# A change to a kernel

A Trainium2 kernel in Tile for eight cores. Each change is traced through the code before it is run; then its result is given, and at the end why.

## The inputs

From the reference program:

~~~python
D_MODEL = 1024
BATCH = 1
SEQ = 512
DEPTH = 1
CHUNK = 64
HEAD_DIM = 64
SWA_Q_HEADS = 8
SWA_KV_HEADS = 2
SWA_WINDOW = 128
SWA_WIN_CHUNKS = SWA_WINDOW // CHUNK
FOX_HEADS = 8
FOX_BLOCK = 128
MEM_LEN = 256
MEM_HEADS = 4
MEM_HEAD_DIM = D_MODEL // MEM_HEADS
D_FF = 2816
N_BRANCH = 2
ROPE_THETA = 10000.0
LN_EPS = 1e-5
NEG_INF = -1e30
ALPHA = (2.0 * DEPTH) ** 0.25
BETA = (8.0 * DEPTH) ** -0.25
SWA_Q = SWA_Q_HEADS * HEAD_DIM
SWA_KV = SWA_KV_HEADS * HEAD_DIM
FOX_W = FOX_HEADS * HEAD_DIM
IN_SIZES = (SWA_Q, SWA_KV, SWA_KV, FOX_W, FOX_W, FOX_W, FOX_HEADS, N_BRANCH * D_MODEL)
kernel_name = "hybrid_swa_sink_fox_macaron_deepnorm_layer"
~~~

The reference program's inputs, by name, type and shape, before any split over the cores:

~~~text
x: bfloat16 [1, 512, 1024]
mem: bfloat16 [1, 256, 1024]
ffn1_w_gate: bfloat16 [1, 1024, 2816]
ffn1_w_up: bfloat16 [1, 1024, 2816]
ffn1_w_down: bfloat16 [1, 2816, 1024]
ln1_g: bfloat16 [1, 1024]
ln1_b: bfloat16 [1, 1024]
mix_w_in: bfloat16 [1, 1024, 4360]
mix_b_gate: bfloat16 [1, 2, 1024]
mix_b_forget: bfloat16 [1, 8]
swa_sinks: bfloat16 [1, 8]
mix_w_branch_swa: bfloat16 [1, 512, 1024]
mix_w_branch_fox: bfloat16 [1, 512, 1024]
mix_w_out: bfloat16 [1, 1024, 1024]
ln2_g: bfloat16 [1, 1024]
ln2_b: bfloat16 [1, 1024]
mem_w_q: bfloat16 [1, 1024, 1024]
mem_w_k: bfloat16 [1, 1024, 1024]
mem_w_v: bfloat16 [1, 1024, 1024]
mem_w_o: bfloat16 [1, 1024, 1024]
ln3_g: bfloat16 [1, 1024]
ln3_b: bfloat16 [1, 1024]
ffn2_w_gate: bfloat16 [1, 1024, 2816]
ffn2_w_up: bfloat16 [1, 1024, 2816]
ffn2_w_down: bfloat16 [1, 2816, 1024]
ln4_g: bfloat16 [1, 1024]
ln4_b: bfloat16 [1, 1024]
~~~

## The kernel

This version passes the check below. Parts that the changes do not touch are left out, as marked.

~~~python
import numpy as np
import ml_dtypes
import concourse.bass as bass
import concourse.tile as tile
from concourse import mybir
BF = mybir.dt.bfloat16
F32 = mybir.dt.float32
ACT = mybir.ActivationFunctionType
ALU = mybir.AluOpType
AX = mybir.AxisListType
GROUP = [list(range(8))]
CORES = ("core_a", "core_b", "hbm")
ALPHA = 2.0 ** 0.25
EPS = 1e-5
NEG = -1e30
SYNC = mybir.DependencyInfo(mybir.DependencyClass.Sync, mybir.DependencyReason.DATA)
LN_SET, EXP_SET, SILU_SET = "natural_log_exp_and_others", "exp_and_others", "silu_and_others"
def input_shard_spec():
    return {
        "ffn1_w_gate": (None, None, CORES),
        "ffn1_w_up": (None, None, CORES),
        "ffn1_w_down": (None, CORES, None),
        "ffn2_w_gate": (None, None, CORES),
        "ffn2_w_up": (None, None, CORES),
        "ffn2_w_down": (None, CORES, None),
        "mem_w_k": (None, None, CORES),
        "mem_w_v": (None, None, CORES),
    }
def _constants():
    bf = ml_dtypes.bfloat16
    pos = np.arange(512, dtype=np.float64)
    inv = 10000.0 ** (-np.arange(32, dtype=np.float64) / 32)
    ang = pos[None, :] * np.tile(inv, 2)[:, None]
    rope = np.tile(np.stack([np.cos(ang), np.sin(ang)], axis=1), (2, 1, 1)).astype(bf)
    ident = np.eye(128)
    rot = np.zeros((128, 128))
    for m in range(128):
        if m % 64 < 32:
            rot[m + 32, m] = -1.0
        else:
            rot[m - 32, m] = 1.0
    causal = np.where(np.arange(128)[None, :] <= np.arange(128)[:, None], 0.0, NEG)
    q, k = np.arange(128)[:, None] // 64, np.arange(192)[None, :] // 64 - 1
    band = np.where((k <= q) & (k >= q - 1), 0.0, NEG)
    first = np.where(band[:, 64:] == 0.0, 0.0, NEG)
    res = []
    for a in (ALPHA, 2 * ALPHA):
        h = np.float64(bf(a))
        res += [ident * h, ident * np.float64(bf(a - h))]
    mats = np.concatenate([ident, rot, causal, band, first] + res, axis=1).astype(bf)
    pick = np.zeros((8, 40, 128))
    for c in range(8):
        pick[c, c::32, :] = -8.0
    return rope, mats, pick.astype(bf)
def kernel(tc, ins, outs):
    nc = tc.nc
    out = outs[0]
    pid = nc.partition_id()
    rope_np, mats_np, pick_np = _constants()
    rope_d = nc.inline_tensor(rope_np, name="rope_table")
    mats_d = nc.inline_tensor(mats_np, name="mats_table")
    pick_d = nc.inline_tensor(pick_np, name="pick_table")
    V, S, T, G = nc.vector, nc.scalar, nc.tensor, nc.gpsimd
    def after(dma, inst):
        tc.add_manual_dep(dma.ins, inst.ins.name, SYNC, reason="keep the DMA queues short")
    E = mybir.EngineType
    with tc.sbuf_pool(name="sb", bufs=1) as sb, tc.psum_pool(name="ps", bufs=1) as ps, \
            tc.manual_schedule(engines={E.PE, E.Activation, E.DVE, E.SP}):
        def bank(name="pb", dt=F32, cols=512):
            return ps.tile([128, cols], dt, tag="pb", bufs=8, name=name)
        xx = sb.tile([128, 2, 4, 1024], BF, tag="xx", name="xx")
        xtok = xx[:, 0]
        mats = sb.tile([128, mats_np.shape[1]], BF, name="mats")
        def load_x(t):
            nc.sync.dma_start(out=xtok[:, t, :], in_=ins["x"][0, t * 128:(t + 1) * 128, :])
        S.dma_start(out=mats[:, 0:128], in_=mats_d[:, 0:128])
        load_x(0)
        load_x(1)
        ident, rotm, causal = mats[:, 0:128], mats[:, 128:256], mats[:, 256:384]
        band, first = mats[:, 384:576], mats[:, 576:704]
        alpha1 = [mats[:, 704 + 128 * i:832 + 128 * i] for i in range(2)]
        alpha2 = [mats[:, 960 + 128 * i:1088 + 128 * i] for i in range(2)]
        def load_ffn(n, between=lambda: None):
            wg = sb.tile([128, 8, 352], BF, tag="wg", name=f"wg{n}")
            wu = sb.tile([128, 8, 352], BF, tag="wu", name=f"wu{n}")
            wd = sb.tile([128, 3, 1024], BF, tag="wd", name=f"wd{n}")
            for hf in range(2):
                for w, k in ((wg, "gate"), (wu, "up")):
                    nc.sync.dma_start(out=w[:, 4 * hf:4 * hf + 4, :], in_=ins[f"ffn{n}_w_{k}"][0].rearrange("(k p) f -> p k f", p=128)[:, 4 * hf:4 * hf + 4, :])
                if hf == 0:
                    between()
            d = ins[f"ffn{n}_w_down"]
            nc.sync.dma_start(out=wd[:, 0:2, :], in_=d[0, 0:256, :].rearrange("(k p) f -> p k f", p=128))
            nc.sync.dma_start(out=wd[0:96, 2, :], in_=d[0, 256:352, :])
            return wg, wu, wd
        def load_x_rest():
            load_x(2)
            load_x(3)
        wg1, wu1, wd1 = load_ffn(1, load_x_rest)
        vrow = sb.tile([80, 128], BF, name="vrow")
        NV = ["ln1_g", "ln1_b", "ln2_g", "ln2_b", "ln3_g", "ln3_b", "ln4_g", "ln4_b"]
        for i, n in enumerate(NV):
            G.dma_start(out=vrow[8 * i:8 * i + 8, :], in_=ins[n][0].rearrange("(k p) -> k p", p=128))
        bfor = sb.tile([8, 1], BF, name="bfor")
        G.dma_start(out=bfor[:], in_=ins["mix_b_forget"].rearrange("o h -> h o"))
        for i in range(2):
            G.dma_start(out=vrow[64 + i:65 + i, :], in_=ins["mix_b_gate"][0, i].rearrange("(k p) -> k p", p=128)[bass.ds(pid, 1), :])
        sinkb = sb.tile([128, 1], BF, name="sinkb")
        G.dma_start(out=sinkb[:], in_=ins["swa_sinks"][0:1, bass.ds(pid, 1)].partition_broadcast(128))
        pick = sb.tile([40, 128], BF, name="pick")
        G.dma_start(out=pick[:], in_=pick_d[bass.ds(pid, 1), :, :].rearrange("o h m -> h (o m)"))
        w_in = ins["mix_w_in"][0].rearrange("(k p) f -> p k f", p=128)
        wmix = sb.tile([128, 8, 3, 2, 64], BF, name="wmix")
        kvh = (pid >> 2) * 64
        for j, cols in enumerate(((768 + 64 * pid, 1280 + 64 * pid), (64 * pid, 512 + kvh), (1792 + 64 * pid, 640 + kvh))):
            for b in range(2):
                nc.sync.dma_start(out=wmix[:, :, j, b, :], in_=w_in[:, :, bass.ds(cols[b], 64)])
        wfor = sb.tile([128, 8, 8], BF, name="wfor")
        nc.sync.dma_start(out=wfor[:], in_=w_in[:, :, 2304:2312])
        nc.sync.dma_start(out=mats[:, 128:], in_=mats_d[:, 128:])
        rope = sb.tile([128, 2, 512], BF, name="rope")
        memtok = sb.tile([128, 2, 1024], BF, tag="memtok", name="memtok")
        nc.sync.dma_start(out=memtok[:], in_=ins["mem"][0].rearrange("(m p) d -> p m d", p=128))
        memw = sb.tile([128, 2, 8, 128], BF, tag="memw", name="memw")
        for i, k in enumerate(("mem_w_k", "mem_w_v")):
            nc.sync.dma_start(out=memw[:, i], in_=ins[k][0].rearrange("(p k) f -> p k f", k=8))
        wgt = sb.tile([128, 8, 2, 128], BF, name="wgt")
        memT = sb.tile([128, 8, 256], BF, tag="memT", name="memT")
        wbr = sb.tile([128, 8, 1024], BF, name="wbr")
        wbr_fox = ins["mix_w_branch_fox"][0].rearrange("(h p) f -> p h f", p=64)
        nc.sync.dma_start(out=wbr[0:64, 0:4], in_=wbr_fox[:, 0:4])
        nc.sync.dma_start(out=rope[:], in_=rope_d[:, :, :])
        wbr_swa = ins["mix_w_branch_swa"][0].rearrange("(h p) f -> p h f", p=64)
        warm = sb.tile([128, 512], BF, name="warm")
        V.memset(warm[:], 0.0)
        ones = sb.tile([128, 128], BF, name="ones")
        V.memset(ones[:], 1.0 / 1024)
        one8 = sb.tile([8, 1], F32, name="one8")
        V.memset(one8[:], 1.0)
        eps1 = sb.tile([128, 1], F32, name="eps1")
        V.memset(eps1[:], EPS)
        eps4 = sb.tile([128, 1], F32, name="eps4")
        V.memset(eps4[:], 4 * EPS)
        psb = sb.tile([128, 4, 256], BF, name="psb")
        G.memset(psb[:], 0.0)
        fsend = sb.tile([40, 68], BF, name="fsend")
        G.memset(fsend[:], 0.0)
        pp = sb.tile([40, 8], BF, name="pp")
        G.memset(pp[:], 0.0)
        vf1 = sb.tile([128, 4, 65], BF, name="vf1")
        vs1 = sb.tile([128, 4, 65], BF, name="vs1")
        vsp = sb.tile([128, 4, 65], BF, name="vsp")
# ... lines 153 to 155 left out
        def spin(n):
            p = bank("pw")
            for i in range(n):
                T.matmul(p[:], warm[:, 0:128], warm[:], start=True, stop=True)
        S.preload_act_table_set(SILU_SET)
        spin(5)
        xT = xx[:, 1].rearrange("p a b -> p (a b)").rearrange("p (k t) -> p k t", k=8)
        def transpose_x(t, pk):
            for k in range(8):
                T.transpose(pk[k // 4][:, k % 4 * 128:k % 4 * 128 + 128], xtok[:, t, k * 128:(k + 1) * 128], ident)
            S.copy(xT[:, 0:4, t * 128:(t + 1) * 128], pk[0][:, 0:512].rearrange("p (k t) -> p k t", k=4))
            V.tensor_copy(xT[:, 4:8, t * 128:(t + 1) * 128], pk[1][:, 0:512].rearrange("p (k t) -> p k t", k=4))
        for t in range(2):
            transpose_x(t, [bank("xtp", BF), bank("xtp", BF)])
        xlate = [bank("xtp", BF, 1024) for _ in range(2)]
        xown = sb.tile([128, 8, 64], BF, name="xown")
        def late_x(t):
            transpose_x(t, [xlate[i][:, 512 * (t - 2):512 * (t - 1)] for i in range(2)])
        def ffn_hidden(xin, wg, wu, n, early):
            h = sb.tile([128, 3, 512], BF, tag="h", name=f"h{n}")
            w2 = (wg, wu)
            pa, pb = bank("pga"), bank("pgb")
            acc = [[bank("pgu") for i in range(2)] for f in range(2)]
            def part(f, i, kk, t0=0, t1=512):
                for k in kk:
                    T.matmul(acc[f][i][:, t0:t1], w2[i][:, k, f * 128:f * 128 + 128], xin(k, t0, t1), start=k == 0 and t0 == 0, stop=k == 7, skip_group_check=True)
            def part64(kk, t0=0, t1=512):
                for k in kk:
                    for i in range(2):
                        T.matmul(pa[64 * i:64 * i + 64, t0:t1], w2[i][:, k, 256:320], xin(k, t0, t1), start=k == 0 and t0 == 0, stop=k == 7, skip_group_check=True)
            def part32(kk):
                for k in kk:
                    for j in range(2):
                        for i in range(2):
                            r = 64 * j + 32 * i
                            T.matmul(pb[r:r + 32, 0:256], w2[i][:, k, 320:352], xin(k, 256 * j, 256 * j + 256), start=k == 0, stop=k == 7, tile_position=(0, r))
            def silu():
                return sb.tile([128, 512], F32, tag="silu", bufs=2, name="silu")
            def glu(f):
                s = silu()
                S.activation(s[:], acc[f][0][:], ACT.Silu)
                V.scalar_tensor_tensor(out=h[:, f, :], in0=s[:], scalar=0.5, in1=acc[f][1][:], op0=ALU.mult, op1=ALU.mult)
            early(part, part64, part32)
            kk = range(4, 8)
            part64(kk)
            part32(kk)
            s = silu()
            S.activation(s[64:128, :], pa[0:64, :], ACT.Silu)
            V.scalar_tensor_tensor(out=h[0:64, 2, :], in0=s[64:128, :], scalar=0.5, in1=pa[64:128, :], op0=ALU.mult, op1=ALU.mult)
            s = silu()
            for j in range(2):
                g, u = slice(64 * j, 64 * j + 32), slice(64 * j + 32, 64 * j + 64)
                S.activation(s[u, 0:256], pb[g, 0:256], ACT.Silu)
                V.scalar_tensor_tensor(out=h[64:96, 2, 256 * j:256 * j + 256], in0=s[u, 0:256], scalar=0.5, in1=pb[u, 0:256], op0=ALU.mult, op1=ALU.mult)
            for f in range(2):
                for i in range(2):
                    part(f, i, kk)
                glu(f)
            S.preload_act_table_set(LN_SET)
            return h
        FT = [128, 128, 96]
        FORDER = [0, 2, 1]
        PIECES = [(0, 4), (4, 6), (6, 7), (7, 8)]
        def ffn_down(h, wd, n):
            send = [sb.tile([128, 8, (b - a) * 64], BF, tag=f"ys{i}", name=f"ys{i}") for i, (a, b) in enumerate(PIECES)]
            recv = [sb.tile([128, 8, (b - a) * 64], BF, tag=f"yr{i}", name=f"yr{i}") for i, (a, b) in enumerate(PIECES)]
            for i, (a, b) in enumerate(PIECES):
                banks = {}
                stagger = FORDER[:2] if i == 0 else []
                for dt in range(a, b) if i == 0 else ():
                    banks[dt] = bank("pd")
                    for f in stagger:
                        w = FT[f]
                        T.matmul(banks[dt][:], wd[0:w, f, dt * 128:(dt + 1) * 128], h[0:w, f, :], start=f == 0, stop=False)
                for dt in range(a, b):
                    dst = send[i][:, :, (dt - a) * 64:(dt - a + 1) * 64]
                    view = lambda p: p.rearrange("p (s t) -> p s t", t=64)
                    if dt < 7:
                        p = banks[dt] if i == 0 else bank("pd")
                        for f in FORDER[len(stagger):]:
                            w = FT[f]
                            T.matmul(p[:], wd[0:w, f, dt * 128:(dt + 1) * 128], h[0:w, f, :], start=f == 0, stop=f == 1)
                        if dt % 2:
                            S.copy(dst, view(p[:]))
                        else:
                            V.tensor_copy(dst, view(p[:]))
                    else:
                        for c in range(2):
                            p = bank("pd")
                            for f in FORDER:
                                w = FT[f]
                                T.matmul(p[:, 0:256], wd[0:w, f, dt * 128:(dt + 1) * 128], h[0:w, f, 256 * c:256 * c + 256], start=f == 0, stop=f == 1)
                            if c:
                                fin = V.tensor_copy(dst[:, 4:8], view(p[:, 0:256]))
                            else:
                                S.copy(dst[:, 0:4], view(p[:, 0:256]))
            with tc.collective(replica_groups=GROUP, shared_outs=[y[:] for y in recv], sems=len(PIECES)) as cc:
                for i in range(len(PIECES)):
                    inc = cc.remote_dma_broadcast_einops(recv[i][:], send[i][:], remote_sem=cc.sems[i], rearrange="R p S f -> S p R f")
                    cc.wait_inc(cc.sems[i], inc, acquire=[recv[i][:]])
            return recv, fin
        THIRDS = [(0, 2), (2, 4), (4, 8)]
        def layer_norm(parts, zpart, vi, eps, name, pieces, on_piece=lambda a, b, x: None, fill=lambda: spin(8), act_fill=lambda: None, vec_fill=lambda: None):
            z = sb.tile([128, 8, 64], F32, tag="z", name="z")
            zb = sb.tile([128, 8, 2, 64], BF, tag="zb", name="zb")
            pst, pmean = bank("pst"), bank("pmean")
            src = []
            for i, (a, b) in enumerate(parts):
# ... lines 264 to 266 left out
                if b == 8:
                    V.tensor_tensor(out=zb[:, a:b, 1, :], in0=zb[:, a:b, 0, :], in1=zb[:, a:b, 0, :], op=ALU.mult)
                else:
                    S.activation(zb[:, a:b, 1, :], zb[:, a:b, 0, :], ACT.Square)
            for a, b in parts:
                for k in range(a, b):
                    T.matmul(pmean[:, 0:64], ones[:], zb[:, k, 0, :], start=k == 0, stop=k == 7)
                    T.matmul(pst[:, 0:128], ones[:], zb[:, k].rearrange("p a t -> p (a t)"), start=k == 0, stop=k == 7)
            fill()
            msq = sb.tile([128, 64], F32, tag="msq", name="msq")
            S.activation(msq[:], pmean[:, 0:64], ACT.Square)
            act_fill()
            mean = sb.tile([128, 64], F32, tag="mean", name="mean")
            V.tensor_copy(mean[:], pst[:, 0:64])
            xo = sb.tile([128, 8, 64], BF, name=name)
            u = sb.tile([128, 8, 64], BF, tag="lnu", name="lnu")
            var = sb.tile([128, 64], F32, tag="var", name="var")
            V.tensor_tensor(out=var[:], in0=pst[:, 64:128], in1=msq[:], op=ALU.subtract)
            V.tensor_scalar(out=var[:], in0=var[:], scalar1=0.0, scalar2=None, op0=ALU.max)
            rstd = sb.tile([128, 64], F32, tag="rstd", name="rstd")
            S.activation(rstd[:], var[:], ACT.Ln, bias=eps[:])
            S.activation(rstd[:], rstd[:], ACT.Exp, scale=-0.5)
            def rep(t, n):
                return t[:].unsqueeze(1).to_broadcast([128, n, 64])
            def center(a, b):
                for c, d, p in src:
                    e, f = max(a, c), min(b, d)
                    if e < f:
                        V.tensor_tensor(out=z[:, e:f], in0=p[:, e - c:f - c], in1=rep(mean, f - e), op=ALU.subtract)
                        yield
            def gain(a, b):
                V.tensor_tensor(out=z[:, a:b], in0=z[:, a:b], in1=vrep[:, vi, a:b], op=ALU.mult)
            def scale(a, b):
                V.tensor_tensor(out=u[:, a:b], in0=z[:, a:b], in1=rep(rstd, b - a), op=ALU.mult)
            def shift(a, b):
                fin = V.tensor_tensor(out=xo[:, a:b], in0=u[:, a:b], in1=vrep[:, vi + 1, a:b], op=ALU.add)
                on_piece(a, b, xo)
                return fin
            def chain(a, b):
                yield from center(a, b)
                for f in (gain, scale, shift):
                    last = f(a, b)
                    yield last
            first, *others = [chain(*p) for p in pieces]
            for n, fin in enumerate(first):
                if n == 1:
                    vec_fill()
            lead, tail = others if len(others) == 2 else (iter(()), others[0])
            for fin in lead:
                next(tail, None)
            for fin in tail:
                pass
            return xo, fin
        def ffn_residual(xres, recv):
            banks = {}
            for a, b in PIECES:
                banks[a] = bank("pr")
                for i in range(2):
                    T.matmul(banks[a][:, 0:(b - a) * 64], alpha1[i], xres[:, a:b].rearrange("p a t -> p (a t)"), start=i == 0, stop=False)
            def zpart(a, b):
                p = banks[a][:, 0:(b - a) * 64]
                y = recv[PIECES.index((a, b))]
                for r in range(8):
                    T.matmul(p, ident, y[:, r, :], start=False, stop=r == 7)
                return p
            return zpart
        def gather(cc, xg, xo):
            for (a, b), sem, g in zip(THIRDS, cc.sems, xg):
                inc = cc.remote_dma_broadcast_einops(g.rearrange("p r a t -> p r (a t)"), xo[:, a:b].rearrange("p a t -> p (a t)"),
                                                     remote_sem=sem, repeat="R p f -> S p R f")
                cc.wait_inc(sem, inc, acquire=[g])
        def gathered(name):
            g = sb.tile([128, 8 * 8 * 64], BF, tag="xg", name=name)
            views = [g[:, 512 * a:512 * b].rearrange("p (r a t) -> p r a t", r=8, a=b - a) for a, b in THIRDS]
            def rows(k, t0=0, t1=512):
                i = [a <= k < b for a, b in THIRDS].index(True)
                return views[i][:, t0 // 64:t1 // 64, k - THIRDS[i][0], :]
            def core(k, r):
                i = [a <= k < b for a, b in THIRDS].index(True)
                return views[i][:, r, k - THIRDS[i][0], :]
            return g, views, rows, core
        def vectors():
            vp = bank("vp", BF)
            T.transpose(vp[:, 0:66], vrow[0:66, :], ident[0:66, 0:66])
            vec = sb.tile([128, 66], F32, name="vec")
            V.tensor_copy(vec[:], vp[:, 0:66])
            bgh = sb.tile([128, 2], F32, name="bgh")
            V.tensor_scalar(out=bgh[:], in0=vec[:, 64:66], scalar1=0.5, scalar2=None, op0=ALU.mult)
            vrep = sb.tile([128, 8, 8, 64], BF, name="vrep")
            for i in range(8):
                G.tensor_copy(vrep[:, i], vec[:, 8 * i:8 * i + 8].unsqueeze(2).to_broadcast([128, 8, 64]))
            sink = sb.tile([128, 1], F32, name="sink")
            V.tensor_copy(sink[:], sinkb[:])
            nsink = sb.tile([128, 1], F32, name="nsink")
            V.tensor_scalar(out=nsink[:], in0=sinkb[:], scalar1=-1.0, scalar2=None, op0=ALU.mult)
            bfor32 = sb.tile([8, 1], F32, name="bfor32")
            V.tensor_copy(bfor32[:], bfor[:])
            return vec, bgh, vrep, sink, nsink, bfor32
        def early1(part, part64, part32):
            kk = range(4)
            def both(t0, t1):
                for i in range(2):
                    for f in range(2):
                        part(f, i, kk, t0, t1)
            both(0, 256)
            late_x(2)
            part64(kk, 0, 256)
            late_x(3)
            V.tensor_copy(xown[:], xT[:, :, bass.ds(pid * 64, 64)])
            both(256, 384)
            both(384, 512)
            part64(kk, 256, 512)
            part32(kk)
        h1 = ffn_hidden(lambda k, t0, t1: xT[:, k, t0:t1], wg1, wu1, 1, early1)
        vec, bgh, vrep, sink, nsink, bfor32 = vectors()
        yrecv, y_last = ffn_down(h1, wd1, 1)
        for i in range(2):
            d = nc.sync.dma_start(out=wgt[:, :, i, :], in_=w_in[:, :, bass.ds(2312 + 1024 * i + 128 * pid, 128)])
            if not i:
                after(d, y_last)
        nc.sync.dma_start(out=wbr[0:64, 4:8], in_=wbr_fox[:, 4:8])
        nc.sync.dma_start(out=wbr[64:128, 0:2], in_=wbr_swa[:, 0:2])
        kvs = sb.tile([128, 512], BF, name="kvs")
        memb = {}
        def memory_transposes():
            for k in range(0, 8, 2):
                p = memb[k] = bank("mtp", BF)
                for kk in range(2):
                    for m in range(2):
                        T.transpose(p[:, (2 * kk + m) * 128:(2 * kk + m + 1) * 128], memtok[:, m, bass.ds(k + kk, 128, 8)], ident)
        def memory_copy(e, k):
            e(memT[:, k:k + 2, :].rearrange("p a m -> p (a m)"), memb[k][:])
        resid1 = ffn_residual(xown, yrecv)
        x1, x1_last = layer_norm(PIECES, resid1, 0, eps1, "x1", THIRDS, fill=memory_transposes,
                                 act_fill=lambda: memory_copy(S.copy, 0), vec_fill=lambda: memory_copy(V.tensor_copy, 2))
        memory_copy(S.copy, 4)
        memory_copy(S.copy, 6)
        pkv, pv2 = bank("pkv"), bank("pv2")
        for k in range(8):
            T.matmul(pkv[:, 0:256], memw[:, 0, k, :], memT[:, k, :], start=k == 0, stop=k == 7)
            for m in range(2):
                T.matmul(pv2[:, m * 128:(m + 1) * 128], memT[:, k, m * 128:(m + 1) * 128], memw[:, 1, k, :], start=k == 0 and m == 0, stop=k == 7, skip_group_check=True)
        S.copy(kvs[:, 0:256], pkv[:, 0:256])
        kvs_last = V.tensor_copy(kvs[:, 256:512], pv2[:, 0:256])
        x1g, x1v, x1r, x1c = gathered("x1g")
        fg = sb.tile([40, 8, 68], BF, name="fg")
        kvm = sb.tile([128, 8, 512], BF, name="kvm")
        with tc.collective(replica_groups=GROUP, shared_outs=[x1g[:], fg[:], kvm[:]], sems=5) as cc:
            gather(cc, x1v, x1)
            lo, hi = slice(0, 64), slice(64, 128)
            pB, pQ, pK = bank("pB"), bank("pQ"), bank("pK")
            def project(p, j, kk):
                for k in kk:
                    T.matmul(p[:], wmix[:, k, j].rearrange("p a d -> p (a d)"), x1r(k), start=k == 0, stop=k == 7)
            def project_fox(kk):
                for k in kk:
                    T.matmul(pQ[lo, :], wmix[:, k, 0, 0, :], x1r(k), start=k == 0, stop=k == 7)
                    T.matmul(pK[hi, :], wmix[:, k, 0, 1, :], x1r(k), start=k == 0, stop=k == 7)
            def values(kk):
                for k in kk:
                    for r in range(8):
                        T.matmul(pV[64 * (r % 2):64 * (r % 2) + 64, r // 2 * 128:r // 2 * 128 + 128], x1c(k, r), wmix[:, k, 2].rearrange("p a d -> p (a d)"),
                                 start=k == 0 and r < 2, stop=k == 7, skip_group_check=True)
            project_fox(range(2))
            project(pB, 1, range(2))
            pf = bank("pf")
            for k in range(8):
                T.matmul(pf[0:8, 0:64], wfor[:, k, :], x1[:, k, :], start=k == 0, stop=k == 7)
            fz = sb.tile([8, 64], F32, name="fz")
            fa = sb.tile([8, 64], F32, name="fa")
            S.activation(fa[:], pf[0:8, 0:64], ACT.Abs, bias=bfor32[:])
            S.activation(fa[:], fa[:], ACT.Exp, scale=-1.0)
            S.activation(fa[:], fa[:], ACT.Ln, bias=1.0)
            V.tensor_scalar(out=fz[:], in0=pf[0:8, 0:64], scalar1=bfor32[:], scalar2=None, op0=ALU.add)
            fl = sb.tile([8, 64], F32, name="fl")
            V.scalar_tensor_tensor(out=fl[:], in0=fz[:], scalar=0.0, in1=fa[:], op0=ALU.min, op1=ALU.subtract)
            V.tensor_tensor_scan(out=fz[:], data0=one8[:].to_broadcast([8, 64]), data1=fl[:], initial=0.0, op0=ALU.mult, op1=ALU.add)
            V.tensor_copy(fsend[0:8, 0:64], fz[:])
            V.tensor_tensor(out=fsend[32:40, 0:64], in0=fz[:], in1=fsend[0:8, 0:64], op=ALU.subtract)
            fsend_last = V.tensor_tensor(out=fsend[0:8, 64:65], in0=fz[:, 63:64], in1=fsend[0:8, 63:64], op=ALU.subtract)
            S.preload_act_table_set(EXP_SET)
            pc, prot, pV = bank("pc"), bank("prot"), bank("pV")
            project_fox(range(2, 4))
            project(pB, 1, range(2, 4))
            values(range(2))
            inc = cc.remote_dma_broadcast_einops(fg[:], fsend[:], remote_sem=cc.sems[3], repeat="R p f -> S p R f")
            cc.wait_inc(cc.sems[3], inc, acquire=[fg[:]])
            inc = cc.remote_dma_broadcast_einops(kvm[:], kvs[:], remote_sem=cc.sems[4], repeat="R p f -> S p R f")
            cc.wait_inc(cc.sems[4], inc, acquire=[kvm[:]])
        project_fox(range(4, 8))
        project(pB, 1, range(4, 8))
        qf = sb.tile([64, 512], BF, name="qf")
        kf = sb.tile([64, 512], BF, name="kf")
        S.copy(qf[:], pQ[lo, :])
        S.copy(kf[:], pK[hi, :])
        tot = sb.tile([8, 8], F32, name="tot")
        V.tensor_tensor(out=tot[:], in0=fg[0:8, :, 63], in1=fg[0:8, :, 64], op=ALU.add)
        pre = sb.tile([8, 9], F32, name="pre")
        V.tensor_tensor_scan(out=pre[:, 1:9], data0=one8[:].to_broadcast([8, 8]), data1=tot[:], initial=0.0, op0=ALU.mult, op1=ALU.add)
        V.tensor_copy(pp[0:8, 1:8], pre[:, 1:8])
        V.tensor_tensor(out=pp[32:40, 1:8], in0=pre[:, 1:8], in1=pp[0:8, 1:8], op=ALU.subtract)
        braw = sb.tile([128, 512], BF, name="braw")
# ... lines 469 to 472 left out
        ra = sb.tile([128, 512], F32, tag="silu", bufs=2, name="ra")
        V.tensor_tensor(out=ra[:], in0=pB[:], in1=rope[:, 0, :], op=ALU.mult)
        crep = sb.tile([128, 512], F32, tag="crep", name="crep")
        crep_last = S.copy(crep[:], pc[:])
        wout = sb.tile([128, 8, 1024], BF, tag="xx", name="wout")
        src = ins["mix_w_out"][0].rearrange("(k p) f -> p k f", p=128)
        after(nc.sync.dma_start(out=wbr[64:128, 2:8], in_=wbr_swa[:, 2:8]), fsend_last)
        after(nc.sync.dma_start(out=wout[:, 0:4], in_=src[:, 0:4]), crep_last)
        wqo = sb.tile([128, 2, 8, 1024], BF, name="wqo")
        wq_src, wo_src = [ins[n][0].rearrange("(k p) f -> p k f", p=128) for n in ("mem_w_q", "mem_w_o")]
        def softmax(i, pscore, cols, n, mask, nm, init, dst):
            tt = sb.tile([128, 512], F32, tag="tt", bufs=4, name="tt")
            V.tensor_tensor_reduce(out=tt[:, 0:n], in0=pscore[:, cols:cols + n], in1=mask, scale=-0.125, scalar=init, op0=ALU.add, op1=ALU.min, accum_out=nm[:, i:i + 1])
            S.activation(dst, tt[:, 0:n], ACT.Exp, scale=-1.0, bias=nm[:, i:i + 1])
        nmf = sb.tile([128, 4], F32, name="nmf")
        pj = [sb.tile([128, 128 * (i + 1)], BF, name=f"pj{i}") for i in range(4)]
        def fox_scores(i):
            p = bank("psf")
            qi = slice(128 * i, 128 * i + 128)
            if i:
                T.matmul(p[:, 0:128 * i], qf[:, qi], kf[:, 0:128 * i], start=True, stop=True)
            T.matmul(p[:, qi], qf[:, qi], kf[:, qi], start=True, stop=False)
            T.matmul(p[:, qi], ident, causal, start=False, stop=True)
            return p
        def fox_exp(i, p):
            n = 128 * (i + 1)
            softmax(i, p, 0, n, crep[:, 0:n], nmf, 3e38, pj[i][:])
        def fox_transpose(p, i, c):
            for t in range(i + 1):
                T.transpose(p[:, c + 128 * t:c + 128 * t + 128], pj[i][:, 128 * t:128 * t + 128], ident)
        def fox_values(i, p, ptj):
            for t in range(i + 1):
                T.matmul(p[:, i % 2, 0, :], ptj[:, 128 * t:128 * t + 128], vf1[:, t, :], start=t == 0, stop=t == i)
        def swa_transpose(h, p):
            for i in (2 * h, 2 * h + 1):
                for b in range(2):
                    T.transpose(p[:, 256 * (i % 2) + 128 * b:256 * (i % 2) + 128 * b + 128], psb[:, i, 128 * b:128 * b + 128], ident)
        def swa_values(i, p, ptj):
            c = 256 * (i % 2)
            for b, v in enumerate((vsp[:, max(i - 1, 0), :], vs1[:, i, :])):
                T.matmul(p[:, i % 2, 1, :], ptj[:, c + 128 * b:c + 128 * b + 128], v, start=b == 0, stop=b == 1)
        ot = sb.tile([128, 512], BF, name="ot")
        osb = sb.tile([128, 4, 2, 64], BF, name="osb")
        inv = sb.tile([128, 2, 2, 2], F32, name="inv")
        def normalise(p, h):
            V.reciprocal(inv[:, h], p[:, :, :, 64])
            V.tensor_tensor(out=osb[:, 2 * h:2 * h + 2].rearrange("p i j d -> p (i j) d"), in0=p[:, :, :, 0:64].rearrange("p i j d -> p (i j) d"),
                            in1=inv[:, h].rearrange("p i j -> p (i j)").unsqueeze(2).to_broadcast([128, 4, 64]), op=ALU.mult)
        def features(h):
            p = bank("pot", BF)
            for i in range(2):
                T.transpose(p[:, 128 * i:128 * i + 128], osb[:, 2 * h + i].rearrange("p j d -> p (j d)"), ident)
            return V.tensor_copy(ot[:, 256 * h:256 * h + 256], p[:, 0:256])
        gsend = sb.tile([128, 2, 8, 64], BF, tag="memtok", name="gsend")
        def gate_matmuls(p, b, kk):
            for k in kk:
                T.matmul(p[:], wgt[:, k, b, :], x1r(k), start=k == 0, stop=k == 7)
        rb = sb.tile([128, 512], F32, tag="silu", bufs=2, name="rb")
        qr = sb.tile([64, 512], BF, name="qr")
        kr = sb.tile([64, 512], BF, name="kr")
# ... lines 533 to 539 left out
        V.tensor_tensor(out=rb[:], in0=prot[:], in1=rope[:, 1, :], op=ALU.mult)
        G.tensor_tensor(out=qr[:], in0=ra[lo, :], in1=rb[lo, :], op=ALU.add)
# ... lines 542 to 544 left out
        after(nc.sync.dma_start(out=wout[:, 4:8], in_=src[:, 4:8]), kr_last)
        values(range(2, 8))
        pv4 = pV[:].rearrange("p (t d) -> p t d", t=4)
        nms = sb.tile([128, 4], F32, name="nms")
# ... lines 549 to 558 left out
        t32 = sb.tile([128, 896], BF, name="t32")
        t10 = sb.tile([128, 384], BF, name="t10")
        u0 = sb.tile([128, 512], BF, name="u0")
        u1 = sb.tile([128, 512], BF, name="u1")
# ... lines 563 to 601 left out
        gr = sb.tile([128, 2, 8, 64], BF, tag="memT", name="gr")
        oh = sb.tile([128, 8, 64], BF, name="oh")
        with tc.collective(replica_groups=GROUP, shared_outs=[gr[:], oh[:]], sems=3) as cc:
            for i, (dst, src) in enumerate(((gr[:, 0], gsend[:, 0]), (oh[:], ot[:].rearrange("p (s t) -> p s t", s=8)), (gr[:, 1], gsend[:, 1]))):
                inc = cc.remote_dma_broadcast_einops(dst, src, remote_sem=cc.sems[i], rearrange="R p S f -> S p R f")
                cc.wait_inc(cc.sems[i], inc, acquire=[dst])
        m1 = sb.tile([128, 8, 64], F32, tag="silu", bufs=2, name="m1")
        m2 = sb.tile([128, 8, 64], F32, tag="silu", bufs=2, name="m2")
        mT = sb.tile([128, 8, 64], BF, name="mT")
# ... lines 611 to 618 left out
        def gated(c, b, m):
            sl = slice(4 * c, 4 * c + 4)
            V.scalar_tensor_tensor(out=m[:, sl], in0=gr[:, b, sl, :], scalar=1.0, in1=pbr[c][b][:, 0:256].rearrange("p (a t) -> p a t", a=4), op0=ALU.add, op1=ALU.mult)
        gated(0, 0, m1)
        gated(1, 0, m1)
        for c in range(2):
            gated(c, 1, m2)
            sl = slice(4 * c, 4 * c + 4)
            V.tensor_tensor(out=mT[:, sl], in0=m1[:, sl], in1=m2[:, sl], op=ALU.add)
        for i, w in enumerate((wq_src, wo_src)):
            for a, b in ((0, 2), (2, 4), (4, 8)):
                d = nc.sync.dma_start(out=wqo[:, i, a:b], in_=w[:, a:b])
                if not i and a < 4:
                    after(d, gate_last if a else ot_last)
        wg2, wu2, wd2 = load_ffn(2)
        HALVES = [(0, 4), (4, 8)]
        def dense(xin, w, name, res=None):
            banks = [bank(name), bank(name)]
            if res:
                for c in range(2):
                    for i in range(2):
                        T.matmul(banks[c][:, 0:256], res[0][i], res[1][:, 4 * c:4 * c + 4].rearrange("p a t -> p (a t)"), start=i == 0, stop=False, skip_group_check=True)
            for kh in range(2):
                for c in range(2):
                    for dt in range(4):
                        for k in range(4 * kh, 4 * kh + 4):
                            T.matmul(banks[c][:, dt * 64:(dt + 1) * 64], w[:, k, (4 * c + dt) * 128:(4 * c + dt + 1) * 128], xin[:, k, :],
                                     start=k == 0 and dt == 0 and not res, stop=k == 7, skip_group_check=True)
            return banks
        def dense_residual(xres, diag, xin, w, name):
            banks = dense(xin, w, name, (diag, xres))
            return lambda a, b: banks[a // 4][:, 0:256]
        x2, _ = layer_norm(HALVES, dense_residual(x1, alpha2, mT, wout, "pout"), 2, eps4, "x2", HALVES)
        qm = sb.tile([128, 8, 64], BF, name="qm")
        pqm = dense(x2, wqo[:, 0], "pqm")
        S.activation(qm[:, 0:4].rearrange("p a t -> p (a t)"), pqm[0][:, 0:256], ACT.Copy, scale=1.0 / 16)
        V.tensor_scalar(out=qm[:, 4:8].rearrange("p a t -> p (a t)"), in0=pqm[1][:, 0:256], scalar1=1.0 / 16, scalar2=None, op0=ALU.mult)
        mm = sb.tile([128, 2], F32, name="mm")
        ml = sb.tile([128, 2], F32, name="ml")
        pm = sb.tile([128, 2, 256], BF, name="pm")
        pmt = sb.tile([128, 2, 2, 128], BF, name="pmt")
        pom = [bank("pom0"), bank("pom1")]
        om = sb.tile([128, 8, 64], BF, name="om")
        psm = [bank("psm0"), bank("psm1")]
        ptm = [bank("ptm0", BF), bank("ptm1", BF)]
        for a in range(2):
            for i in range(2):
                for hf in range(2):
                    T.matmul(psm[a][64 * hf:64 * hf + 64, 0:256], qm[:, 4 * a + 2 * hf + i, :], kvm[:, 4 * a + 2 * hf + i, 0:256], start=i == 0, stop=i == 1)
            V.tensor_reduce(out=mm[:, a:a + 1], in_=psm[a][:, 0:256], axis=AX.X, op=ALU.max, negate=True)
            S.activation(pm[:, a, :], psm[a][:, 0:256], ACT.Exp, bias=mm[:, a:a + 1], accum_out=ml[:, a:a + 1])
        for a in range(2):
            V.reciprocal(ml[:, a:a + 1], ml[:, a:a + 1])
            V.tensor_scalar(out=pm[:, a, :], in0=pm[:, a, :], scalar1=ml[:, a:a + 1], scalar2=None, op0=ALU.mult)
            for m in range(2):
                T.transpose(ptm[a][:, m * 128:(m + 1) * 128], pm[:, a, 128 * m:128 * m + 128], ident)
            if a:
                S.copy(pmt[:, a].rearrange("p m q -> p (m q)"), ptm[a][:, 0:256])
            else:
                V.tensor_copy(pmt[:, a].rearrange("p m q -> p (m q)"), ptm[a][:, 0:256])
        for a in range(2):
# ... lines 680 to 685 left out
            if a:
                S.copy(om[:, 4:8].rearrange("p a t -> p (a t)"), pom[a][:, 0:256])
            else:
                V.tensor_copy(om[:, 0:4].rearrange("p a t -> p (a t)"), pom[a][:, 0:256])
        x3, _ = layer_norm(HALVES, dense_residual(x2, alpha1, om, wqo[:, 1], "pwo"), 4, eps1, "x3", THIRDS)
        x3g, x3v, x3r, _ = gathered("x3g")
        with tc.collective(replica_groups=GROUP, shared_outs=[x3g[:]], sems=3) as cc:
            gather(cc, x3v, x3)
        S.preload_act_table_set(SILU_SET)
        spin(4)
        def early2(part, part64, part32):
            for kk in (range(2), range(2, 4)):
                for f in range(2):
                    for i in range(2):
                        part(f, i, kk)
                part64(kk)
                part32(kk)
        h2 = ffn_hidden(x3r, wg2, wu2, 2, early2)
        y2recv, _ = ffn_down(h2, wd2, 2)
        x4t = sb.tile([64, 2, 512], BF, tag="memw", name="x4t")
        def to_tokens(a, b, x):
            c = a // 4
            p = bank("px", BF)
            for i in range(4):
                T.transpose(p[0:64, 128 * i:128 * i + 128], x[:, 4 * c + i, :], ident)
            if c:
                V.tensor_copy(x4t[:, c, :], p[0:64, :])
            else:
                S.copy(x4t[:, c, :], p[0:64, :])
        layer_norm(PIECES, ffn_residual(x3, y2recv), 6, eps1, "x4", HALVES, to_tokens)
        ogt = sb.tile([64, 2, 8, 512], BF, tag="xx", name="og")
        og = [ogt[:, i] for i in range(2)]
        with tc.collective(replica_groups=GROUP, shared_outs=[ogt[:]], sems=2) as cc:
            for hf in range(2):
                inc = cc.remote_dma_broadcast_einops(og[hf], x4t[:, hf, :], remote_sem=cc.sems[hf], repeat="R p f -> S p R f")
                cc.wait_inc(cc.sems[hf], inc, acquire=[og[hf]])
        for hf in range(2):
            nc.sync.dma_start(out=out[0].rearrange("(r p) f -> p r f", r=8)[:, :, 512 * hf:512 * hf + 512], in_=og[hf])
~~~

## The check

Each version is built for the chip and then run in the instruction-level simulator with its race detector on. The run must end, and the outputs must be finite and agree with the reference within bounds. A version can fail by a data race, a semaphore race, a deadlock, NaN or inf, wrong values, a read of memory that it has not written, or a refusal by the build. The simulator fills memory that was never written with NaN and refuses most reads of bytes that still belong to an earlier tile. Tile gives a tile its slot at its first write; tiles of one tag take their slots in the order in which the code first writes them, while other ready work may be reordered; a deadlock over slots is found when the kernel is built.

## Change 1, to the kernel above

~~~diff
--- before.py
+++ after.py
@@ -3,6 +3,7 @@
 import concourse.bass as bass
 import concourse.tile as tile
 from concourse import mybir
+from concourse.libnrt import PhysicalAddress, get_dma_mask_from_physical, logical_to_physical_core_id
 BF = mybir.dt.bfloat16
 F32 = mybir.dt.float32
 ACT = mybir.ActivationFunctionType
@@ -47,7 +48,8 @@
     for a in (ALPHA, 2 * ALPHA):
         h = np.float64(bf(a))
         res += [ident * h, ident * np.float64(bf(a - h))]
-    mats = np.concatenate([ident, rot, causal, band, first] + res, axis=1).astype(bf)
+    pair = (np.arange(128)[:, None] % 64 == np.arange(128)[None, :] % 64) / 1024
+    mats = np.concatenate([ident, rot, causal, band, first] + res + [pair], axis=1).astype(bf)
     pick = np.zeros((8, 40, 128))
     for c in range(8):
         pick[c, c::32, :] = -8.0
@@ -97,16 +99,20 @@
             load_x(2)
             load_x(3)
         wg1, wu1, wd1 = load_ffn(1, load_x_rest)
-        vrow = sb.tile([80, 128], BF, name="vrow")
-        NV = ["ln1_g", "ln1_b", "ln2_g", "ln2_b", "ln3_g", "ln3_b", "ln4_g", "ln4_b"]
+        vrow = sb.tile([50, 128], BF, name="vrow")
+        NV = ["ln1_g", "ln1_b", "ln2_g", "ln2_b", "ln3_g", "ln3_b"]
         for i, n in enumerate(NV):
             G.dma_start(out=vrow[8 * i:8 * i + 8, :], in_=ins[n][0].rearrange("(k p) -> k p", p=128))
         bfor = sb.tile([8, 1], BF, name="bfor")
         G.dma_start(out=bfor[:], in_=ins["mix_b_forget"].rearrange("o h -> h o"))
         for i in range(2):
-            G.dma_start(out=vrow[64 + i:65 + i, :], in_=ins["mix_b_gate"][0, i].rearrange("(k p) -> k p", p=128)[bass.ds(pid, 1), :])
+            G.dma_start(out=vrow[48 + i:49 + i, :], in_=ins["mix_b_gate"][0, i].rearrange("(k p) -> k p", p=128)[bass.ds(pid, 1), :])
         sinkb = sb.tile([128, 1], BF, name="sinkb")
         G.dma_start(out=sinkb[:], in_=ins["swa_sinks"][0:1, bass.ds(pid, 1)].partition_broadcast(128))
+        gb4 = sb.tile([128, 2, 512], BF, name="gb4")
+        for i, n in enumerate(("ln4_g", "ln4_b")):
+            for hf in range(2):
+                G.dma_start(out=gb4[64 * hf:64 * hf + 64, i, :], in_=ins[n][0:1, 512 * hf:512 * hf + 512].partition_broadcast(64))
         pick = sb.tile([40, 128], BF, name="pick")
         G.dma_start(out=pick[:], in_=pick_d[bass.ds(pid, 1), :, :].rearrange("o h m -> h (o m)"))
         w_in = ins["mix_w_in"][0].rearrange("(k p) f -> p k f", p=128)
@@ -347,21 +353,23 @@
             return g, views, rows, core
         def vectors():
             vp = bank("vp", BF)
-            T.transpose(vp[:, 0:66], vrow[0:66, :], ident[0:66, 0:66])
-            vec = sb.tile([128, 66], F32, name="vec")
-            V.tensor_copy(vec[:], vp[:, 0:66])
+            T.transpose(vp[:, 0:50], vrow[0:50, :], ident[0:50, 0:50])
+            vec = sb.tile([128, 50], F32, name="vec")
+            V.tensor_copy(vec[:], vp[:, 0:50])
             bgh = sb.tile([128, 2], F32, name="bgh")
-            V.tensor_scalar(out=bgh[:], in0=vec[:, 64:66], scalar1=0.5, scalar2=None, op0=ALU.mult)
-            vrep = sb.tile([128, 8, 8, 64], BF, name="vrep")
-            for i in range(8):
+            V.tensor_scalar(out=bgh[:], in0=vec[:, 48:50], scalar1=0.5, scalar2=None, op0=ALU.mult)
+            vrep = sb.tile([128, 6, 8, 64], BF, name="vrep")
+            for i in range(6):
                 G.tensor_copy(vrep[:, i], vec[:, 8 * i:8 * i + 8].unsqueeze(2).to_broadcast([128, 8, 64]))
+            pair = sb.tile([128, 128], F32, name="pair")
+            V.tensor_copy(pair[:], mats[:, 1216:1344])
             sink = sb.tile([128, 1], F32, name="sink")
             V.tensor_copy(sink[:], sinkb[:])
             nsink = sb.tile([128, 1], F32, name="nsink")
             V.tensor_scalar(out=nsink[:], in0=sinkb[:], scalar1=-1.0, scalar2=None, op0=ALU.mult)
             bfor32 = sb.tile([8, 1], F32, name="bfor32")
             V.tensor_copy(bfor32[:], bfor[:])
-            return vec, bgh, vrep, sink, nsink, bfor32
+            return bgh, vrep, pair, sink, nsink, bfor32
         def early1(part, part64, part32):
             kk = range(4)
             def both(t0, t1):
@@ -378,7 +386,7 @@
             part64(kk, 256, 512)
             part32(kk)
         h1 = ffn_hidden(lambda k, t0, t1: xT[:, k, t0:t1], wg1, wu1, 1, early1)
-        vec, bgh, vrep, sink, nsink, bfor32 = vectors()
+        bgh, vrep, pair, sink, nsink, bfor32 = vectors()
         yrecv, y_last = ffn_down(h1, wd1, 1)
         for i in range(2):
             d = nc.sync.dma_start(out=wgt[:, :, i, :], in_=w_in[:, :, bass.ds(2312 + 1024 * i + 128 * pid, 128)])
@@ -701,23 +709,87 @@
                 part64(kk)
                 part32(kk)
         h2 = ffn_hidden(x3r, wg2, wu2, 2, early2)
-        y2recv, _ = ffn_down(h2, wd2, 2)
-        x4t = sb.tile([64, 2, 512], BF, tag="memw", name="x4t")
-        def to_tokens(a, b, x):
-            c = a // 4
-            p = bank("px", BF)
-            for i in range(4):
-                T.transpose(p[0:64, 128 * i:128 * i + 128], x[:, 4 * c + i, :], ident)
-            if c:
-                V.tensor_copy(x4t[:, c, :], p[0:64, :])
-            else:
-                S.copy(x4t[:, c, :], p[0:64, :])
-        layer_norm(PIECES, ffn_residual(x3, y2recv), 6, eps1, "x4", HALVES, to_tokens)
-        ogt = sb.tile([64, 2, 8, 512], BF, tag="xx", name="og")
-        og = [ogt[:, i] for i in range(2)]
-        with tc.collective(replica_groups=GROUP, shared_outs=[ogt[:]], sems=2) as cc:
-            for hf in range(2):
-                inc = cc.remote_dma_broadcast_einops(og[hf], x4t[:, hf, :], remote_sem=cc.sems[hf], repeat="R p f -> S p R f")
-                cc.wait_inc(cc.sems[hf], inc, acquire=[og[hf]])
-        for hf in range(2):
-            nc.sync.dma_start(out=out[0].rearrange("(r p) f -> p r f", r=8)[:, :, 512 * hf:512 * hf + 512], in_=og[hf])
+        COLS = [(64 * a, 64 * b) for a, b in PIECES]
+        send = [sb.tile([128, 8, b - a], BF, tag=f"ys{i}", name=f"zs{i}") for i, (a, b) in enumerate(COLS)]
+        recv = [sb.tile([128, 8, b - a], BF, tag=f"yr{i}", name=f"zr{i}") for i, (a, b) in enumerate(COLS)]
+        for i, (a, b) in enumerate(COLS):
+            n = b - a
+            per = 4 if i == 3 else 512 // n
+            banks = [bank("pt") for _ in range(8 // per)]
+            def partial(j, ff):
+                for s in range(per):
+                    for f in ff:
+                        w = FT[f]
+                        for hf in range(2):
+                            T.matmul(banks[j][64 * hf:64 * hf + 64, s * n:s * n + n], h2[0:w, f, 64 * (per * j + s):64 * (per * j + s) + 64], wd2[0:w, f, 512 * hf + a:512 * hf + b],
+                                     start=f == 0 and s == 0, stop=f == 1, skip_group_check=True)
+            if i == 0:
+                for j in range(len(banks)):
+                    partial(j, FORDER[:2])
+            for j, p in enumerate(banks):
+                partial(j, FORDER[2:] if i == 0 else FORDER)
+                src, dst = p[:, 0:per * n].rearrange("p (s f) -> p s f", f=n), send[i][:, per * j:per * j + per, :]
+                if (j + (i == 3)) % 2:
+                    S.copy(dst, src)
+                else:
+                    V.tensor_copy(dst, src)
+        with tc.collective(replica_groups=GROUP, shared_outs=[y[:] for y in recv], sems=len(COLS)) as cc:
+            for i in range(len(COLS)):
+                inc = cc.remote_dma_broadcast_einops(recv[i][:], send[i][:], remote_sem=cc.sems[i], rearrange="R p S f -> S p R f")
+                cc.wait_inc(cc.sems[i], inc, acquire=[recv[i][:]])
+        pz = [bank("pz") for _ in COLS]
+        for (a, b), p in zip(COLS, pz):
+            for j in range(a // 128, (b + 127) // 128):
+                c0, c1 = max(a, 128 * j), min(b, 128 * j + 128)
+                for i in range(2):
+                    for hf in range(2):
+                        T.matmul(p[64 * hf:64 * hf + 64, c0 - a:c1 - a], x3[:, 4 * hf + j, :], alpha1[i][:, c0 - 128 * j:c1 - 128 * j],
+                                 start=i == 0 and c0 == a, stop=False, skip_group_check=True)
+        stat = sb.tile([128, 4, 2], F32, name="stat")
+        junk = sb.tile([128, 256], BF, name="junk")
+        pst = bank("pst")
+        for i, ((a, b), p) in enumerate(zip(COLS, pz)):
+            for r in range(8):
+                T.matmul(p[:, 0:b - a], ident, recv[i][:, r, :], start=False, stop=r == 7, skip_group_check=True)
+            V.tensor_reduce(out=stat[:, i, 0:1], in_=p[:, 0:b - a], axis=AX.X, op=ALU.add)
+            S.activation(junk[:, 0:b - a], p[:, 0:b - a], ACT.Square, accum_out=stat[:, i, 1:2])
+        for i in range(4):
+            T.matmul(pst[:, 0:2], pair[:], stat[:, i, :], start=i == 0, stop=i == 3)
+        ms = sb.tile([128, 2], F32, name="ms")
+        V.tensor_copy(ms[:], pst[:, 0:2])
+        nvar = sb.tile([128, 1], F32, name="nvar")
+        V.scalar_tensor_tensor(out=nvar[:], in0=ms[:, 0:1], scalar=ms[:, 0:1], in1=ms[:, 1:2], op0=ALU.mult, op1=ALU.subtract)
+        V.tensor_scalar(out=nvar[:], in0=nvar[:], scalar1=0.0, scalar2=None, op0=ALU.min)
+        rs = sb.tile([128, 1], F32, name="rs")
+        S.activation(rs[:], nvar[:], ACT.Ln, scale=-1.0, bias=eps1[:])
+        S.activation(rs[:], rs[:], ACT.Exp, scale=-0.5)
+        zn = sb.tile([128, 512], F32, tag="z", name="zn")
+        x4 = sb.tile([128, 512], BF, tag="memw", name="x4")
+        nb = sb.tile([128, 1], F32, name="nb")
+        V.tensor_scalar(out=zn[:, 0:256], in0=pz[0][:, 0:256], scalar1=ms[:, 0:1], scalar2=rs[:], op0=ALU.subtract, op1=ALU.mult)
+        V.tensor_scalar(out=nb[:], in0=ms[:, 0:1], scalar1=rs[:], scalar2=-1.0, op0=ALU.mult, op1=ALU.mult)
+        for (a, b), p in zip(COLS[1:], pz[1:]):
+            S.activation(zn[:, a:b], p[:, 0:b - a], ACT.Identity, scale=rs[:], bias=nb[:])
+        for c in range(2):
+            sl = slice(256 * c, 256 * c + 256)
+            V.tensor_tensor(out=zn[:, sl], in0=zn[:, sl], in1=gb4[:, 0, sl], op=ALU.mult)
+            V.tensor_tensor(out=x4[:, sl], in0=zn[:, sl], in1=gb4[:, 1, sl], op=ALU.add)
+        og = sb.tile([128, 2, 8, 256], BF, tag="xx", name="og")
+        with tc.collective(replica_groups=GROUP, shared_outs=[og[:]], sems=2) as cc:
+            for arm in tc.SwitchCoreId([mybir.EngineType.Pool], n=256):
+                rank = arm.logical % 8
+                def route(r):
+                    return logical_to_physical_core_id(arm.logical - rank + r, arm.node_id_4)
+                here, there = route(rank), route(0)
+                at = PhysicalAddress.from_phys(there, node_id=arm.node_id_4)
+                for c in range(2):
+                    cc.remote_dma(og[:, c, rank, :], x4[:, 256 * c:256 * c + 256], remote_sem=cc.sems[c], pid=at.pnc, routing_id=at.rid,
+                                  dma_engine_mask=get_dma_mask_from_physical(here, there))
+                if rank == 0:
+                    for c in range(2):
+                        total = sum(bin(get_dma_mask_from_physical(route(r), there)).count("1") for r in range(8))
+                        cc.wait_inc(cc.sems[c], total, acquire=[og[:, c]])
+        rows = out[0].rearrange("(r t) (h f) -> h t r f", t=64, h=2)
+        for c in range(2):
+            for hf, e in ((0, nc.sync), (1, S)):
+                e.dma_start(out=rows[hf][:, :, 256 * c:256 * c + 256], in_=og[64 * hf:64 * hf + 64, c])
~~~

### Trace

1. The hunks in order.
 - Import: three names from `concourse.libnrt`.
 - `_constants`: appends a `[128,128]` block `pair` to `mats`.
 - Vectors on the G queue: `vrow` shrinks from 80 to 50 rows; the gate-bias rows move to 48 and 49; new `gb4` `[128,2,512]`.
 - `vectors()`: 50-column transpose, `vrep` with 6 rows, F32 `pair`; `vec` is no longer returned.
 - The call of `vectors()`.
 - Tail: FFN2's down projection is token-major (tags `ys*`, `yr*`, banks `pt`). The final norm uses `pz`, `pst`, `stat`, `junk`, `zn` (tag `z`) and `x4` (tag `memw`). `og` (tag `xx`) is filled by `cc.remote_dma` under `tc.SwitchCoreId` with two semaphores, then stored by SP and ACT queues.

2. Does `pair` sit at 1216? The blocks are 128+128+128+192+128 = 704, four alpha blocks bring it to 1216, and `pair` ends at 1344. `nc.sync.dma_start(out=mats[:, 128:], in_=mats_d[:, 128:])` carries it. 1/1024 is exact in bf16. `V.tensor_copy(pair[:], mats[:, 1216:1344])` comes after that load. Closed.

3. Do the moved vector rows agree? Six names fill rows 0 to 47 and two bias rows fill 48 and 49. `T.transpose(vp[:, 0:50], vrow[0:50, :], ident[0:50, 0:50])` reads exactly those. `bgh` reads `vec[:, 48:50]`. The remaining `layer_norm` calls pass vi = 0, 2 and 4, so `vrep` rows 0 to 5 suffice. Printed lines use `vec` nowhere else; unprinted lines are not judged. `gb4` partitions 0 to 63 take features 0 to 511, and 64 to 127 take 512 to 1023.

4. Does the new `partial` loop keep its accumulation bits? For i=0, n=256 and per=2, giving four banks. At j=0, s=0, f=0 the two `hf` matmuls have start=True and output partitions 0-63 and 64-127. The Trainium skill's PSUM page states that a first matmul clears the whole bank only in the quadrants it writes, so neither half clears the other. f=2 then adds. s=1, f=0 has start=False on cleared columns 256-511, so it overwrites and sets. The late f=1 adds everywhere.
 For i=1, n=128, per=4, two banks. For i=2, n=64, per=8, one bank. For i=3, per=4, two banks with 256 columns used. The last stationary slice for i=3, j=1, s=3 is `h2[..., 448:512]`, in range. f=2 uses w=96 on both operands, rows that `h` and `wd` hold. The accumulation is right.

5. Could the eight `pb` slots deadlock? Nine `pt` banks, four `pz` and one `pst` are first written in code order. Every `pt` is evacuated by `S.copy` or `V.tensor_copy`, which need nothing later from the PE. i=0 holds four at once, and FFN2's hidden banks free through their GLU reads. Four `pz` and one `pst` fit eight. No cycle.

6. Do send and receive sizes fit their tags? `zs0` is `[128,8,256]`, equal to `ys0` `[128,8,4*64]`; the others are 128, 64 and 64 wide, also equal. After the exchange, `recv[p, r, f]` holds rank r's partial for partition 64*hf + token. Closed.

7. Are `pz` columns covered? (0,256) gives j = 0, 1; (256,384) gives j = 2; (384,448) gives j = 3 with alpha columns 0-63; (448,512) gives j = 3 with columns 64-127. `x3[:, 4 * hf + j, :]` is feature block 512*hf + 128*j, matching the partition half. Only `c0 == a` starts, so for (0,256) the j=1 columns overwrite on clear bits. The identity matmuls then add over all 128 partitions.

8. Is the norm arithmetic right? Sum and square sum go to F32 `stat`; `pair` adds partition p and p±64 and divides by 1024. Both operands of that matmul are F32. `nvar` = mean² − E[z²] ≤ 0; `Ln` with scale -1 gives ln(var+eps); `Exp` with -0.5 gives rstd. `nb` = −mean·rstd. The V path (piece 0) and the S path (pieces 1 to 3) agree. `accum_out` without initialisation is the form that `ml` has. V and S reads of one `pz` bank are ordered by Tile's bank-level dependencies. Each instruction reads one PSUM tensor. No fault.

9. Space: `gb4` +2048, `pair` +512, `junk` +512, `mats` +256, `vrep` −2048, the old `x4` tile −1024, `vec` −64, and five small tiles at 32 each, +160. Net is 352 bytes. The total is not formed here, as some lines are left out, so no refusal follows from this count.

10. Who writes `og`? Rank r runs `cc.remote_dma(og[:, c, rank, :], x4[...], ..., pid=at.pnc, routing_id=at.rid, ...)`, with `there = route(0)`. At rank 0 the destination is its own `og[:, c, 0, :]`; at rank 3 it is rank 0's `og[:, c, 3, :]`; at rank 7, rank 0's slot 7. Rank 0 therefore receives all 8 × 256 columns for both c. No DMA targets ranks 1 to 7.

11. Is rank 0's wait exact? `total` adds the mask populations of all eight routes, one mask per sender, and each semaphore receives one DMA per sender. If each masked engine posts one, the sum is the full count, so no subset can meet it. The two pieces use separate semaphores. Each wait acquires `og[:, c]` before the stores. Closed for rank 0.

12. What do ranks 1 to 7 do next? `if rank == 0:` guards only the wait. The final loop `e.dma_start(out=rows[hf][...], in_=og[64 * hf:64 * hf + 64, c])` stands outside the switch, so all eight cores run it. The removed block broadcast to all ranks ("R p f -> S p R f") and waited on all; both went with it.
 Could another line write `og` on rank 3? The only writer is in step 10. Tag `xx` last held `wout`, `[128,8,1024]` at 16384 bytes per partition, filled by `wout[:, 0:4]` and `wout[:, 4:8]`. `og` needs 8192 of those bytes, so on rank 3 the store reads bytes whose last writer was `wout`. They are finite, so NaN would not show.

13. Do the store shapes fit? `rows[hf]` is `[64 t, 8 r, 512 f]`; its 256-column slice equals `og[64*hf:64*hf+64, c]` = `[64,8,256]`. Rank 0's result is correct. Only `arm.logical % 8` chooses behaviour, and nothing skips the store elsewhere.

14. Weighing. Projection, norm and rank 0's gather hold up by steps 4 to 11. The one place left is step 12: on seven cores the store reads `og` bytes that nobody wrote under that name and that last held `wout`. The check refuses such a read, and it occurs on every schedule. The forecast is a refused stale read. The doubt is whether declaring `shared_outs=[og[:]]` already makes the bytes count as owned by `og` and only rank 0's output is compared; in that case the version would pass.

Verdict before the run: it reads memory that it has not written, or goes out of bounds (chance of passing: 45 in 100).

### Result

The version read memory that it had not written, or went out of bounds.

~~~text
concourse.bass_interp.WorkerFailure: Worker process crashed during simulation: 2 (exit code 1), 3 (exit code 1), 4 (exit code 1), 5 (exit code 1), 6 (exit code 1), 7 (exit code 1), 8 (exit code 1)
Worker 2 raised RuntimeError: Attempt to read data for sbuf tensor og_1902 (id: 157) accessed memory that's potentially conflicting with
- wout_727 (line 485, id: 78)
(The other workers' errors are in this exception's `raised`, and on stderr.)
~~~

## Trying a fix

Step 12 found this fault: the refused read of `og_1902` over `wout_727` is its store outside the switch, and workers 2 to 8 fit ranks 1 to 7. The repair can confine the stores to the core that receives data; rank 0's arm already selects it on Pool.

~~~diff
--- before.py
+++ after.py
@@ -776,4 +776,5 @@
             V.tensor_tensor(out=x4[:, sl], in0=zn[:, sl], in1=gb4[:, 1, sl], op=ALU.add)
         og = sb.tile([128, 2, 8, 256], BF, tag="xx", name="og")
+        rows = out[0].rearrange("(r t) (h f) -> h t r f", t=64, h=2)
         with tc.collective(replica_groups=GROUP, shared_outs=[og[:]], sems=2) as cc:
             for arm in tc.SwitchCoreId([mybir.EngineType.Pool], n=256):
@@ -790,6 +791,4 @@
                         total = sum(bin(get_dma_mask_from_physical(route(r), there)).count("1") for r in range(8))
                         cc.wait_inc(cc.sems[c], total, acquire=[og[:, c]])
-        rows = out[0].rearrange("(r t) (h f) -> h t r f", t=64, h=2)
-        for c in range(2):
-            for hf, e in ((0, nc.sync), (1, S)):
-                e.dma_start(out=rows[hf][:, :, 256 * c:256 * c + 256], in_=og[64 * hf:64 * hf + 64, c])
+                        for hf in range(2):
+                            G.dma_start(out=rows[hf][:, :, 256 * c:256 * c + 256], in_=og[64 * hf:64 * hf + 64, c])
~~~

Only rank 0's arm now reads `og`, after both of its sends are issued, and each store waits for the count its arm announced. The other seven cores no longer touch the stale bytes. The space total is unchanged. New risks are the build's handling of ordinary DMAs inside Pool arms, and a check that compares `out` on every core, since ranks 1 to 7 leave it unwritten. Both weigh noticeably. Chance of passing: 57 in 100.

The patched version passed the check.

The run confirms that guarding the stores removes the refused reads, that the build takes ordinary DMAs in Pool arms, and that the check accepts a version in which ranks 1 to 7 never write `out`. It was not run on a chip. The patch cures the fault: no core now stores bytes it did not receive. It gives up the split of the four stores over the SP and ACT queues, and only rank 0's core holds a result.

## Why change 1 failed

The rule comes from the message and the check's text: most reads of bytes that still belong to an earlier tile are refused. Listing `og` in `shared_outs` did not lift it, as the failure shows. Before the change, the "R p f -> S p R f" broadcasts filled the receive tile on every core, and every core's store waited for the count that `cc.wait_inc` declared.

On a chip those stores would copy stale finite weights into `out` on seven cores, and rank 0's bytes are untouched. So likely only the checker objects (not run).

The trace in hindsight. Step 12 decided it, joined to step 10. Recounted: the 352 bytes of step 9, the nine `pt` banks of step 5, and 8192 against 16384 in step 12 all hold.

Step 11 rested on a guess, "If each masked engine posts one"; the patched version keeps that wait, so the simulator accepts the count. The doubt in step 14 about `shared_outs=[og[:]]` is settled: the declaration did not make the bytes readable as `og`. Its other half, that only rank 0's output is compared, is supported by the pass of the patched version, in which seven cores store nothing.

To carry over. When a broadcast to all cores is replaced by sends to one core, check every later read of the receive buffer that still runs on the other cores, and who writes those bytes there under that tile's name.
